# A change to a kernel

A Trainium2 kernel in raw Bass. Each change is traced through the code before it is run; then its result is given, and at the end why.

## The inputs

From the reference program:

~~~python
D_MODEL = 1024
BATCH = 1
SEQ = 256
DEPTH = 1
GDN_HEADS = 8
GDN_DK = 128
GDN_DV = 128
GDN_CONV = 4
GDN_CHUNK = 64
NSA_HEADS = 8
NSA_GROUPS = 2
NSA_DH = 128
CMP_BLOCK = 32
CMP_STRIDE = 16
CMP_HIDDEN = 256
SEL_BLOCK = 64
SEL_TOPN = 16
WINDOW = 512
NSA_Q_BLOCK = 32
FORCE_BONUS = 1000.0
REL_BUCKETS = 32
REL_MAX_DIST = 1024
FFN_HIDDEN = ((8 * D_MODEL + 3 * 256 - 1) // (3 * 256)) * 256
NORM_EPS = 1e-6
GDN_QK_W = GDN_HEADS * GDN_DK
GDN_V_W = GDN_HEADS * GDN_DV
NSA_W = NSA_HEADS * NSA_DH
NSA_KV_W = NSA_GROUPS * NSA_DH
IN_SPLITS = (GDN_QK_W, GDN_QK_W, GDN_V_W, GDN_V_W, GDN_HEADS, GDN_HEADS,
             NSA_W, 6 * NSA_KV_W, 3 * NSA_HEADS, 2 * D_MODEL)
IN_WIDTH = sum(IN_SPLITS)
kernel_name = "hybrid_gdn_nsa_gated_merge_swiglu"
_drawn_inputs = setup_inputs
def setup_inputs(seed: int = 0) -> dict:
    key = jax.random.key(seed)
    ks = jax.random.split(key, 21)
    L = DEPTH
    f32 = jnp.float32
    def nrm(k, shape, scale):
        return jax.random.normal(k, shape, f32) * scale
    dt = jnp.exp(jax.random.uniform(ks[5], (L, GDN_HEADS), f32, math.log(1e-3), math.log(1e-1)))
    return {
        "x": nrm(ks[0], (BATCH, SEQ, D_MODEL), 1.0),
        "norm1_w": 1.0 + nrm(ks[1], (L, D_MODEL), 0.02),
        "w_in": nrm(ks[2], (L, D_MODEL, IN_WIDTH), D_MODEL ** -0.5),
        "conv_w": nrm(ks[3], (L, GDN_CONV, 2 * GDN_QK_W + GDN_V_W), GDN_CONV ** -0.5),
        "a_log": jnp.log(jax.random.uniform(ks[4], (L, GDN_HEADS), f32, 1.0, 16.0)),
        "dt_bias": dt + jnp.log(-jnp.expm1(-dt)),
        "gdn_norm_w": 1.0 + nrm(ks[6], (L, GDN_DV), 0.02),
        "cmp_pe": nrm(ks[7], (L, 2, CMP_BLOCK, NSA_DH), 0.02),
        "cmp_w1": nrm(ks[8], (L, 2, CMP_BLOCK * NSA_DH, CMP_HIDDEN), (CMP_BLOCK * NSA_DH) ** -0.5),
        "cmp_w2": nrm(ks[9], (L, 2, CMP_HIDDEN, NSA_DH), CMP_HIDDEN ** -0.5),
        "q_norm_w": 1.0 + nrm(ks[10], (L, NSA_DH), 0.02),
        "k_norm_w": 1.0 + nrm(ks[11], (L, 3, NSA_DH), 0.02),
        "rel_bias": nrm(ks[12], (REL_BUCKETS, NSA_HEADS), 0.5),
        "w_proj_a": nrm(ks[13], (L, GDN_V_W, D_MODEL), GDN_V_W ** -0.5),
        "w_proj_b": nrm(ks[14], (L, NSA_W, D_MODEL), NSA_W ** -0.5),
        "w_out": nrm(ks[15], (L, D_MODEL, D_MODEL), D_MODEL ** -0.5),
        "norm2_w": 1.0 + nrm(ks[16], (L, D_MODEL), 0.02),
        "w_gate": nrm(ks[17], (L, D_MODEL, FFN_HIDDEN), D_MODEL ** -0.5),
        "w_up": nrm(ks[18], (L, D_MODEL, FFN_HIDDEN), D_MODEL ** -0.5),
        "w_down": nrm(ks[19], (L, FFN_HIDDEN, D_MODEL), FFN_HIDDEN ** -0.5),
    }
def setup_inputs(seed=0):
    import zlib
    import numpy as np
    out = dict(_drawn_inputs(seed))
    spreads = {}
    factors = {'norm1_w': 4.28,
     'gdn_norm_w': 8.0,
     'cmp_pe': 43.521,
     'q_norm_w': 8.0,
     'k_norm_w': 8.0,
     'norm2_w': 13.517,
     'rel_bias': 4.98}
    for name, (base, spread) in spreads.items():
        noise = np.random.default_rng([zlib.crc32(name.encode()), seed]).standard_normal(out[name].shape)
        drawn = base * np.exp(spread * noise) if base else spread * noise
        out[name] = jnp.asarray(drawn.astype(out[name].dtype))
    for name, factor in factors.items():
        out[name] = (out[name] * factor).astype(out[name].dtype)
    return out
~~~

## The kernel

This version passes the check below. Parts that the changes do not touch are left out, as marked.

~~~python
import math
from contextlib import ExitStack
import concourse.bass as bass
import numpy as np
from concourse import mybir
D_MODEL, SEQ = 1024, 256
HEADS, DH = 8, 128
GROUPS = 2
CMP_BLOCK, CMP_STRIDE, CMP_HIDDEN = 32, 16, 256
NCMP = SEQ // CMP_STRIDE - CMP_BLOCK // CMP_STRIDE + 1
CONV = 4
REL_BUCKETS, REL_MAX_DIST = 32, 1024
FFN = ((8 * D_MODEL + 3 * 256 - 1) // (3 * 256)) * 256
EPS = 1e-6
P = 128
TT = SEQ // P
KT = D_MODEL // P
CW = 256
LEVELS = int(math.log2(P))
# ... lines 20 to 28 left out
ROW_N1, ROW_N2, ROW_GDN, ROW_QN, ROW_KN, ROW_PE = 0, KT, 2 * KT, 2 * KT + 1, 2 * KT + 2, 2 * KT + 5
NROWS = ROW_PE + 2 * CMP_BLOCK
# ... lines 31 to 37 stand in the diff
    out += [("wo", i) for i in range(4)]
    nf = FFN // P
# ... lines 40 to 45 left out
CHUNKS = weight_chunks()
AT = {k: n for n, k in enumerate(CHUNKS)}
# ... lines 48 to 58 left out
SPLIT = [n for n, (k, _) in enumerate(CHUNKS) if k not in UNSPLIT]
SPLIT_NO = {n: s for s, n in enumerate(SPLIT)}
LAST_OF_KIND = (("pb", 3),)
# ... lines 62 to 69 stand in the diff
NB = 4
GRING = 3
def stage_use(name, b):
# ... lines 73 to 101 stand in the diff
                 c_ident, c_upper, c_negmask, c_levels, c_onehot, c_rowvalid, bias_rows, sub_a, sub_d, sub_dt, out):
    f32, f32r, i32, u8 = mybir.dt.float32, mybir.dt.float32r, mybir.dt.int32, mybir.dt.uint8
    ALU, ACT, AX = mybir.AluOpType, mybir.ActivationFunctionType, mybir.AxisListType
    ctx = ExitStack()
    with ctx:
        KB = 1024
        base = 16512
        cursor = [base]
        def at(name, addr, shape, dt=f32):
            return nc.alloc_sbuf_tensor_at(name, shape, dt, offset=addr)
# ... lines 112 to 118 left out
        NRAW, NSPL = 3, 2
# ... lines 120 to 136 left out
        kT, qT, vT, kn, ET, AXb, ATb, Db, DTb = (ar(i, n) for i, n in enumerate(
# ... lines 138 to 154 left out
        g_hi = [ar(8, f"g_hi{i}", (P, SEQ), f32r, off=i * KB) for i in range(4)]
        g_lo = [ar(8, f"g_lo{i}", (P, SEQ), f32r, off=(4 + i) * KB) for i in range(4)]
        out_sb = ar(1, "out_sb", (P, TT, D_MODEL))
# ... lines 158 to 164 stand in the diff
        sub_t = at("sub_t", z_at + 6 * KB, [P, SUB * SUB])
        sub_tt = at("sub_tt", z_at + 7 * KB, [P, SUB * SUB])
# ... lines 167 to 169 left out
        vs, vw = own("vs", [P, TT, GROUPS, DH]), own("vw", [P, TT, GROUPS, DH])
        sc_at = take(4 * KB)
        sc = [at(f"sc{i}", sc_at + i * 2 * KB, [P, 2, SEQ]) for i in range(2)]
        sub_x = at("sub_x", sc_at + 2 * KB, [P, 512])
# ... lines 174 to 179 stand in the diff
        rows_b = at("rows_b", sc_at + 512, [NROWS, P])
        wsm = at("wsm", sc_at + KB, [P, KT, NSMALL])
        wsm_hi = at("wsm_hi", pt_at, [P, KT, NSMALL], f32r)
# ... lines 183 to 187 left out
        vc = at("vc", cursor[0] - KB, [P, DH])
# ... lines 189 to 200 left out
        col = {n: own("c_" + n, [P, HEADS, TT]) for n in (
# ... lines 202 to 215 left out
        def sem(name):
            return ctx.enter_context(nc.semaphore(name))
# ... lines 218 to 223 left out
        x_in, vec_in, ident_in, const_in, levels_in, small_in, misc_in = sem("x_in"), sem("vec_in"), sem("ident_in"), sem("const_in"), sem("levels_in"), sem("small_in"), sem("misc_in")
# ... lines 225 to 227 left out
        ones_set, relb_set, d_init = sem("ones_set"), sem("relb_set"), sem("d_init")
        dve_step, act_step = sem("dve_step"), sem("act_step")
        pre_pe, pre_dve, pre_act = sem("pre_pe"), sem("pre_dve"), sem("pre_act")
        xss, xn_done = sem("xss"), sem("xn_done")
        tr_ready, h_hi_done, h_lo_done = sem("tr_ready"), sem("h_hi_done"), sem("h_lo_done")
        conv_acc, conv_done, conv_sq, colsum = (sem(n) for n in ("conv_acc", "conv_done", "conv_sq", "colsum"))
        cols_ready, rk_ready, rq_ready, rn_ready = sem("cols_ready"), sem("rk_ready"), sem("rq_ready"), sem("rn_ready")
        g_mm = sem("g_mm")
        g_out = [sem(f"g_out{i}") for i in range(GRING)]
        et_ready, kf_ready, ss_ready, on_ready = (sem(n) for n in (
            "et_ready", "kf_ready", "ss_ready", "on_ready"))
# ... lines 239 to 244 stand in the diff
        flat_done = sem("flat_done")
        m_pe, m_out = sem("m_pe"), sem("m_out")
        hid_raw, hid_mm, hid_th, hid_done, pc_s, pc_e = (sem(n) for n in ("hid_raw", "hid_mm", "hid_th", "hid_done", "pc_s", "pc_e"))
        l_mm, s_done, e_done, p_done, t_mm, t_out, v_mm, v_out = (sem(n) for n in (
            "l_mm", "s_done", "e_done", "p_done", "t_mm", "t_out", "v_mm", "v_out"))
        ya_hi_done, ya_lo_done, yb_hi_done, yb_lo_done = (sem(n) for n in ("ya_hi_done", "ya_lo_done", "yb_hi_done", "yb_lo_done"))
        mg_done, pa_done, pb_read, mix_done, mix_hi_done, mix_lo_done = (sem(n) for n in (
            "mg_done", "pa_done", "pb_read", "mix_done", "mix_hi_done", "mix_lo_done"))
        gside, uside = sem("gside"), sem("uside")
        x1_rstd, rows_mm, rows_out, dn_last = sem("x1_rstd"), sem("rows_mm"), sem("rows_out"), sem("dn_last")
        x1_done, gsum_done, usum_done, sg_done, gu_done, g_hi_done, g_lo_done, fin = (sem(n) for n in (
# ... lines 256 to 302 left out
        def wait_use(eng, name, b):
            u = stage_use(name, b)
# ... lines 305 to 310 stand in the diff
            return col[name][:, 2 * b:2 * b + 2, :].rearrange("p h t -> p (h t)")
        def wide_col(name, b):
            return pcol(name, b).unsqueeze(2).to_broadcast([P, 4, P])
        block = ctx.enter_context(nc.Block())
        @block.sync
        def _(sp):
            sp.dma_start(x_sb[:], x[0].rearrange("(t p) d -> p t d", p=P)).then_inc(x_in, 16)
            sp.dma_start(ident[:], c_ident).then_inc(ident_in, 16)
            def load_chunk(n):
# ... lines 320 to 326 left out
                for where, src in chunk_source(n):
                    r = raw[n % NRAW]
                    dst = r[:, :, where] if where is not None else r[:].rearrange("p k c -> p (k c)").rearrange("p (k c) -> p k c", k=2)
# ... lines 330 to 348 left out
        def _(pool):
# ... lines 350 to 352 left out
            nc.gpsimd.memset(relb[:], 1.0).then_inc(relb_set, 1)
# ... lines 354 to 360 stand in the diff
            pool.wait_ge(hi_done, 1)
            nc.gpsimd.tensor_tensor(w_lo[0][:, KT // 2:, :], raw[0][:, KT // 2:, :], w_hi[0][:, KT // 2:, :].bitcast(f32),
                                    ALU.subtract).then_inc(first_lo, 1)
            for k in range(8):
# ... lines 365 to 367 left out
                src = (kT if k < 4 else qT)[:, 4 * (k % 4):4 * (k % 4) + 4, :]
                nc.gpsimd.tensor_tensor(csq[k % 4][:].rearrange("p a (t c) -> p (a t) c", t=TT), src, src, ALU.mult).then_inc(conv_sq, 1)
            pool.dma_start(levels[:], c_levels).then_inc(levels_in, 16)
            pool.wait_ge(conv_done, 12)
            pool.wait_ge(csum_mm, 2)
# ... lines 373 to 393 stand in the diff
            pool.dma_start(sub_d, sub_t[:]).then_inc(sub_back, 16)
# ... lines 395 to 397 left out
            pool.wait_ge(d_init, 2)
# ... lines 399 to 404 stand in the diff
        @block.scalar
        def _(act):
            count = [0]
            def link(ins):
                count[0] += 1
                ins.then_inc(act_step, 1)
                act.wait_ge(act_step, count[0])
# ... lines 412 to 418 left out
            def split_hi(n):
                if n not in SPLIT_NO:
                    return
                s = SPLIT_NO[n]
                act.wait_ge(raw_in[n % NRAW], 16 * loads_before(n))
                if s >= NSPL:
                    act.wait_ge(half_done, 2 * SPLIT[s - NSPL] + 2)
                nc.scalar.activation(w_hi[s % NSPL][:], raw[n % NRAW][:], ACT.Copy).then_inc(hi_done, 1)
# ... lines 427 to 446 left out
                nc.scalar.activation(small_ch[:], ps[7][0:NSMALL, 0:SEQ], ACT.Copy).then_inc(small_raw, 1)
# ... lines 448 to 454 stand in the diff
                act.wait_ge(cols_ready, 2)
                nc.scalar.activation(col["eg"][:], col["gc"][:], ACT.Exp)
                nc.scalar.activation(col["kf"][:], col["gl"][:], ACT.Exp)
                nc.scalar.activation(col["beta"][:], small[:, :, HEADS:2 * HEADS].rearrange("p t h -> p h t"), ACT.Tanh, scale=0.5)
                nc.scalar.activation(gates[:], small[:, :, 2 * HEADS:], ACT.Tanh, scale=0.5).then_inc(pre_act, 1)
            def evacuate(n):
# ... lines 461 to 477 left out
                if kind in ("gk", "gq", "gv"):
# ... lines 479 to 484 left out
                    for a in range(2):
                        ins = nc.scalar.activation(cacc[k % 2][:, a, :], bank[:, a, :], ACT.Copy, scale=tap(k, a, CONV - 1))
# ... lines 487 to 505 left out
                elif kind in ("vs", "vw"):
                    dst = vs if kind == "vs" else vw
# ... lines 508 to 518 left out
            def evacuate_late(n):
# ... lines 520 to 529 left out
                elif kind == "gu":
                    act.wait_ge(gu_done, i + 1)
                    if i >= 4:
                        act.wait_ge(half_done, 2 * AT["dn", (i - 4) // 2] + 1 + i % 2)
                    nc.scalar.activation(g_hi[i % 4][:], gu[i % 2][:], ACT.Copy).then_inc(g_hi_done, 1)
            def conv_step(k):
                    act.wait_ge(conv_acc, k + 1)
                    dst = (kT, qT, vT)[k // 4][:, 4 * (k % 4):4 * (k % 4) + 4, :]
                    nc.scalar.activation(dst, cacc[k % 2][:].rearrange("p a (t c) -> p (a t) c", t=TT), ACT.Silu).then_inc(conv_done, 1)
            def gdn(name):
                for b in range(NB):
                    u = stage_use(name, b)
                    bank, done = gdn_ps[u % GRING], g_out[u % GRING]
                    b4 = bank[:].rearrange("p (q c) -> p q c", q=4)
# ... lines 544 to 551 stand in the diff
                    elif name == "w0":
                        act.wait_ge(g_mm, u + 1)
                        link(nc.scalar.activation(problems(AXb, b)[:, 0:4:2, :], b4[:, 0:2, :], ACT.Copy))
                        nc.scalar.activation(problems(Db, b)[:, 1:4:2, :], b4[:, 2:4, :], ACT.Copy, scale=-1.0).then_inc(done, 1)
                    elif name == "v1":
                        act.wait_ge(g_mm, u + 1)
                        link(nc.scalar.activation(problems(AXb, b)[:, 1:4:2, :], b4[:, 0:2, :], ACT.Copy))
                        for hh in range(2):
                            h = 2 * b + hh
                            ins = nc.scalar.activation(problems(Db, b)[:, 2 * hh + 1, :], b4[:, 2 + hh, :], ACT.Copy,
# ... lines 562 to 569 left out
            def misc(m):
                if m in (TURN_KS, TURN_KW):
                    act.wait_ge(m_pe, m + 1)
                    j = 0 if m == TURN_KS else 1
                    dst = (ksT, kwT)[j][:].rearrange("p g (t c) -> p t g c", t=TT)
# ... lines 575 to 623 left out
            for n in range(len(CHUNKS) + 1):
# ... lines 625 to 627 left out
                else:
                    conv_phase = n <= FIRST_STAGE_SLOT
                    if not conv_phase and n != AT["gu", 1]:
# ... lines 631 to 637 stand in the diff
                        evacuate(n - 1)
                    if CHUNKS[n - 1] not in LAST_OF_KIND:
# ... lines 640 to 653 left out
                if n == AT["mga", 1]:
                    act.wait_ge(zs_done, 4 + NB)
# ... lines 656 to 661 stand in the diff
                    for name in slot_stages(n, half):
                        gdn(name)
                    if n - 1 in (AT["cmpk", 3], AT["cmpv", 3]) and half == 1:
# ... lines 665 to 669 left out
                if n == AT["pa", 0]:
                    act.wait_ge(g_mm, NB * len(STAGES))
# ... lines 672 to 677 left out
        def _(dve):
            count = [0]
            def link(ins):
                count[0] += 1
                ins.then_inc(dve_step, 1)
                dve.wait_ge(dve_step, count[0])
            def split_lo(n):
                if n not in SPLIT_NO:
                    return
                s = SPLIT_NO[n]
                dve.wait_ge(raw_in[n % NRAW], 16 * loads_before(n))
                dve.wait_ge(hi_done, s + 1)
                nc.vector.tensor_tensor(w_lo[s % NSPL][:], raw[n % NRAW][:], w_hi[s % NSPL][:].bitcast(f32),
                                        ALU.subtract).then_inc(lo_done, 1)
# ... lines 692 to 738 left out
                dve.wait_ge(pre_act, 1)
                nc.vector.tensor_tensor(wsm_lo[:], wsm[:], wsm_hi[:].bitcast(f32), ALU.subtract).then_inc(pre_dve, 1)
# ... lines 741 to 747 stand in the diff
                nc.vector.tensor_tensor(col["t0"][:], col["t1"][:], col["t2"][:], ALU.min).then_inc(cols_ready, 1)
                link(nc.vector.tensor_scalar(col["t1"][:], col["t1"][:], 0.0, None, ALU.max))
            def small_gates():
                dve.wait_ge(pre_act, 2)
                link(nc.vector.tensor_tensor(col["t1"][:], col["t1"][:], col["t0"][:], ALU.add))
                nc.vector.scalar_tensor_tensor(col["g"][:], col["t1"][:], -1.0, par[:, 0, :].unsqueeze(2).to_broadcast([P, HEADS, TT]), ALU.mult, ALU.mult).then_inc(pre_dve, 1)
            def decay_factors():
                dve.wait_ge(pre_pe, 5)
                link(nc.vector.tensor_copy(col["gc"][:].rearrange("p h t -> p (h t)"), ps[7][:, 384:400]))
                nc.vector.tensor_tensor(col["gl"][:].rearrange("p h t -> p (h t)"), ps[7][:, 400:416],
                                        col["gc"][:].rearrange("p h t -> p (h t)"), ALU.subtract).then_inc(cols_ready, 1)
# ... lines 759 to 761 left out
                nc.vector.tensor_scalar(col["nbeta"][:], col["beta"][:], -1.0, None, ALU.mult)
                nc.vector.tensor_scalar(gates[:], gates[:], 0.5, 0.5, ALU.mult, ALU.add)
                link(nc.vector.tensor_tensor(col["kf"][:, :, 1], col["beta"][:, :, 1], col["eg"][:, :, 1], ALU.mult))
            def conv(k):
                dve.wait_ge(copied, k + 1)
                step = [0, 0]
                for j in range(CONV - 1):
                    for a in range(2):
                        acc, src = cacc[k % 2][:, a, :], cin[k % 2]
                        if j:
                            dve.wait_ge(dve_step, step[a])
                        ins = nc.vector.scalar_tensor_tensor(acc, src[:, a, j:j + SEQ], tap(k, a, j), acc, ALU.mult, ALU.add)
                        if (j, a) == (CONV - 2, 1):
                            ins.then_inc(conv_acc, 1)
                        else:
                            count[0] += 1
                            step[a] = count[0]
                            ins.then_inc(dve_step, 1)
# ... lines 780 to 785 left out
            def gdn(name):
                for b in range(NB):
# ... lines 788 to 794 stand in the diff
                        for q in range(4):
                            ins = nc.vector.scalar_tensor_tensor(problems(ET, b)[:, q, :], b4[:, q, :], pcol("gc", b)[:, q:q + 1],
                                                                 negmask[:], ALU.subtract, ALU.add)
                        ins.then_inc(done, 1)
                        if b == NB - 1:
                            stage_columns()
                    elif name == "kt":
                        nc.vector.tensor_tensor(problems(kn, b), b4, wide_col("rk", b), ALU.mult).then_inc(done, 1)
# ... lines 803 to 814 stand in the diff
                            dve.wait_ge(levels_in, 16)
                        c = level_columns(name)
                        m = levels[:, l + (LEVELS if name[0] == "Z" else 0), c].unsqueeze(1).to_broadcast([P, 4, c.stop - c.start])
                        nc.vector.copy_predicated(problems(Db if name[0] == "Y" else DTb, b)[:, :, c], m, b4[:, :, c]).then_inc(done, 1)
                    elif name == "s1":
                        link(nc.vector.tensor_copy(problems(Db, b)[:, 0:4:2, :], b4[:, 0:2, :]))
                        nc.vector.tensor_tensor(problems(kT, b)[:, 0:4:2, :], b4[:, 2:4, :],
                                                pcol("rq", b)[:, 0:4:2].unsqueeze(2).to_broadcast([P, 2, P]), ALU.mult).then_inc(done, 1)
                    elif name == "o1":
                        nc.vector.tensor_tensor(problems(kT, b)[:, 1:4:2, :], b4[:, 0:2, :], problems(Db, b)[:, 1:4:2, :],
                                                ALU.add).then_inc(done, 1)
                        wait_use(dve, "o1", b)
                        nc.vector.tensor_tensor(problems(kT, b)[:, 1:4:2, :], problems(kT, b)[:, 1:4:2, :],
                                                pcol("rq", b)[:, 1:4:2].unsqueeze(2).to_broadcast([P, 2, P]), ALU.mult).then_inc(o_ready, 1)
                    elif name == "ot":
                        dve.wait_ge(zs_done, 4)
                        z = zsT[:, 2 * b:2 * b + 2, :].rearrange("p h (t c) -> p (h t) c", t=TT)
# ... lines 832 to 839 stand in the diff
                view = lambda t, o, *dims: bass.AP(t[:].tensor, o, [[t.shape[1], P]] + [list(d) for d in dims])
                down = SUB + 1
                dve.wait_ge(sub_in, 16)
# ... lines 843 to 861 stand in the diff
                            ins = nc.vector.tensor_reduce(view(sub_t, low(f), (SUB, n), (1, n)), view(sub_x, j * n ** 3, (n * n, n), (n, n), (1, n)),
                                                          AX.X, ALU.add)
                        if n == 8 and left is sub_t:
                            ins.then_inc(solved, 1)
# ... lines 866 to 868 left out
                nc.vector.tensor_copy(view(sub_tt, 0, (SUB, SUB), (1, SUB)), view(sub_t, 0, (1, SUB), (SUB, SUB))).then_inc(solved, 1)
# ... lines 870 to 876 left out
            def flatten(c):
# ... lines 878 to 884 left out
                for r in range(2):
                    for g in range(GROUPS):
                        src = cmp_raw[:, c, g, :].rearrange("p (n j) -> p j n", j=CMP_STRIDE)[:, :, r:r + NCMP]
# ... lines 888 to 895 left out
            def misc(m):
# ... lines 897 to 905 left out
                elif m == TURN_LC:
# ... lines 907 to 927 left out
                    for t in range(TT):
                        ins = nc.vector.tensor_tensor(by_t[:, t], by_t[:, t], g0[:, t, :, :, 0], ALU.mult)
# ... lines 930 to 1002 left out
            for n in range(len(CHUNKS) + 1):
# ... lines 1004 to 1006 left out
                else:
                    if n > FIRST_STAGE_SLOT and n != AT["gu", 1]:
                        evacuate(n - 1)
                    if CHUNKS[n - 1] in LAST_OF_KIND:
                        evacuate_late(n - 1)
# ... lines 1012 to 1018 stand in the diff
                    if CHUNKS[n - 1][0] == "wo" and n < AT["gu", 0]:
                        i = CHUNKS[n - 1][1]
# ... lines 1021 to 1043 left out
                if n == 7:
                    dve.wait_ge(csum_tr, 1)
                    inverse_norm("rk", head_sums, 1.0, EPS, 1.0).then_inc(rk_ready, 1)
                    dve.wait_ge(rk_ready, 1)
                if n == 11:
                    dve.wait_ge(csum_tr, 2)
                    inverse_norm("rq", head_sums, 1.0, EPS, DH ** -0.5).then_inc(rq_ready, 1)
                    dve.wait_ge(rq_ready, 1)
# ... lines 1052 to 1057 stand in the diff
                        solve_diagonal()
                    if half == 1 and n - 1 in (AT["cmpk", 3], AT["cmpv", 3]):
                        hidden(0 if n - 1 == AT["cmpk", 3] else 1)
                    if half == 0:
                        if n == AT["ks", 0]:
# ... lines 1063 to 1069 stand in the diff
                        if n == AT["kw", 0] + 1:
                            keys(1)
                        if n == AT["kc", 0] + 1:
# ... lines 1073 to 1092 left out
        def _(pe):
# ... lines 1094 to 1112 left out
            transpose(ps[7][:, 0:CONV * 24], rows_a[:], CONV * 24).then_inc(pre_pe, 1)
# ... lines 1114 to 1120 stand in the diff
                pe.wait_ge(pre_dve, 4)
                for k in range(KT):
# ... lines 1123 to 1133 left out
            def half_chunk(n, half):
                kind, i = CHUNKS[n]
                if n in SPLIT_NO:
                    s = SPLIT_NO[n]
                    hi, lo = w_hi[s % NSPL], w_lo[s % NSPL]
# ... lines 1139 to 1239 left out
            def gdn(name):
                for b in range(NB):
# ... lines 1242 to 1246 left out
                    b4 = gdn_ps[u % GRING][:].rearrange("p (q c) -> p q c", q=4)
                    p4 = lambda t: problems(t, b)
                    mm = lambda q, lhsT, rhs, start=True, stop=True: pe.matmul(b4[:, q, :], lhsT, rhs, start=start, stop=stop)
                    if name == "row":
# ... lines 1251 to 1253 left out
                        for q in range(4):
                            last = mm(q, pcol("g", b)[:, q:q + 1].to_broadcast([P, P]), upper[:])
                    elif name in ("kt", "vt"):
# ... lines 1257 to 1297 stand in the diff
                        pe.wait_ge(kf_ready, b + 1)
# ... lines 1299 to 1302 left out
                    elif name == "s1":
                        wait_use(pe, "w0", b)
                        wait_use(pe, "kq", b)
# ... lines 1306 to 1320 left out
                    last.then_inc(g_mm, 1)
            def misc(m):
# ... lines 1323 to 1328 left out
                        last = transpose(log_ps[:, q * P:(q + 1) * P], key_tok[:, j, q, :])
# ... lines 1330 to 1335 stand in the diff
                                             start=(a == 0), stop=(a == 1))
                elif m == W2_V:
# ... lines 1338 to 1351 left out
                elif m in (TURN_LC, TURN_PC):
                    for b in range(2 * TT):
                        src = sc[0][:].rearrange("p a c -> p (a c)")[:, b * P:(b + 1) * P] if m == TURN_LC else pc[:, b].rearrange("p c n -> p (c n)")
                        last = transpose(log_ps[:, b * P:(b + 1) * P], src)
                last.then_inc(m_pe, 1)
            def unit(i):
# ... lines 1358 to 1378 left out
                if i >= 3:
# ... lines 1380 to 1387 left out
                    rows = slice(32 * (h // 2), 32 * (h // 2) + kk)
# ... lines 1389 to 1470 left out
~~~

## The check

Each version is built for the chip and then run in the instruction-level simulator with its race detector on. The run must end, and the outputs must be finite and agree with the reference within bounds. A version can fail by a data race, a semaphore race, a deadlock, NaN or inf, wrong values, a read of memory that it has not written, or a refusal by the build. The simulator fills memory that was never written with NaN and refuses most reads of bytes that still belong to an earlier tile.

## Change 1, to the kernel above

~~~diff
--- before.py
+++ after.py
@@ -31,7 +31,8 @@
 def weight_chunks():
     out = [("gk", i) for i in range(4)] + [("gq", i) for i in range(4)] + [("gv", i) for i in range(4)]
     out += [("kc", 0), ("vc", 0), ("cmpk", 0), ("cmpk", 1), ("nq", 0), ("nq", 1), ("cmpk", 2), ("nq", 2), ("nq", 3), ("cmpk", 3)]
-    out += [("ks", 0), ("kw", 0)] + [("cmpv", i) for i in range(4)] + [("vs", 0), ("vw", 0)] + [("gz", i) for i in range(4)]
+    out += [("ks", 0), ("kw", 0), ("cmpv", 0), ("vs", 0), ("cmpv", 1), ("vw", 0), ("cmpv", 2), ("gz", 0), ("cmpv", 3)]
+    out += [("gz", i) for i in range(1, 4)]
     out += [("mga", 0), ("mga", 1), ("pa", 0), ("mga", 2), ("pa", 1), ("mga", 3), ("pa", 2), ("pa", 3)]
     for i in range(4):
         out += [("mgb", i), ("pb", i)]
@@ -62,8 +63,7 @@
 SUB = 16
 NSUB = P // SUB
 FIRST_LEVEL = int(math.log2(SUB))
-STAGES = ["row", "kt", "vt", "knT", "gram", "kq", "m1t", "at"]
-BEFORE_SOLVE, SOLVE_AFTER, SOLVE_GAP = len(STAGES), 5, 15
+STAGES = ["row", "kt", "vt", "knT", "gram", "kq"]
 for _l in range(FIRST_LEVEL, LEVELS):
     STAGES += [f"X{_l}"] + ([f"Y{_l}", f"T{_l}"] if _l < LEVELS - 1 else [f"Z{_l}"])
 STAGES += ["w0", "s1", "v1", "o1", "ot"]
@@ -73,29 +73,30 @@
     return NB * STAGES.index(name) + b
 FIRST_STAGE_SLOT = AT["gv", 3] + 1
 UNITS = [(h, t) for h in range(HEADS) for t in range(TT)]
-FIRST_UNIT_SLOT = AT["gz", 1]
+FIRST_UNIT = 2 * AT["gz", 2] + 1
+STAGE_AT = {("kc", 0, 1): "row", ("vc", 0, 0): "kt", ("vc", 0, 1): "vt", ("cmpk", 0, 0): "knT", ("cmpk", 0, 1): "gram", ("cmpk", 1, 0): "kq",
+            ("cmpv", 0, 0): "X4", ("vs", 0, 0): "Y4", ("vs", 0, 1): "T4", ("cmpv", 1, 0): "X5", ("vw", 0, 0): "Y5", ("vw", 0, 1): "T5",
+            ("cmpv", 2, 0): "X6", ("gz", 0, 0): "Z6", ("gz", 0, 1): "w0", ("cmpv", 3, 0): "s1", ("gz", 1, 0): "v1", ("gz", 1, 1): "o1",
+            ("mga", 0, 1): "ot"}
 def slot_stages(n, half):
-    if (n, half) == (AT["mga", 0], 1):
-        return ["ot"]
-    i = 2 * (n - FIRST_STAGE_SLOT) + half - 1
-    if BEFORE_SOLVE <= i < BEFORE_SOLVE + SOLVE_GAP:
-        return []
-    i -= SOLVE_GAP if i >= BEFORE_SOLVE else 0
-    return [STAGES[i]] if 0 <= i < len(STAGES) - 1 else []
-EARLY_SPLIT = {AT["nq", 1]: AT["nq", 2], AT["nq", 3]: AT["ks", 0]}
+    where = CHUNKS[n] + (half,) if n < len(CHUNKS) else None
+    return [STAGE_AT[where]] if where in STAGE_AT else []
+EARLY_SPLIT = {AT["nq", 1]: AT["nq", 2], AT["nq", 3]: AT["ks", 0], AT["kw", 0]: AT["vs", 0],
+               AT["vs", 0]: AT["vw", 0], AT["vw", 0]: AT["gz", 0], AT["gz", 0]: AT["gz", 1]}
+LATE_IN_SLOT = (AT["vs", 0], AT["vw", 0], AT["gz", 0])
 def slot_splits(n):
     if n in EARLY_SPLIT:
         return [EARLY_SPLIT[n]]
     return [] if n + 1 in EARLY_SPLIT.values() else [n + 1]
 def slot_solves(n, half):
-    return 2 * (n - FIRST_STAGE_SLOT) + half - 1 == BEFORE_SOLVE + SOLVE_AFTER
+    return (n, half) == (AT["nq", 1], 0)
 W2_K, TURN_KC, TURN_KS, LOGITS_C, TURN_KW, TURN_LC, TURN_PC, W2_V = range(8)
-MISC_SLOTS = {W2_K: (AT["kw", 0], 0), TURN_KC: (AT["cmpv", 0], 0), TURN_KS: (AT["cmpv", 0], 1), LOGITS_C: (AT["cmpv", 1], 0),
-              TURN_KW: (AT["cmpv", 1], 1), TURN_LC: (AT["vs", 0], 0), TURN_PC: (AT["vw", 0], 0), W2_V: (AT["vw", 0], 1)}
+MISC_SLOTS = {W2_K: (AT["kw", 0], 0), TURN_KC: (AT["cmpv", 0], 0), TURN_KS: (AT["cmpv", 0], 1), LOGITS_C: (AT["vs", 0], 0),
+              TURN_KW: (AT["vs", 0], 1), TURN_LC: (AT["vw", 0], 1), TURN_PC: (AT["gz", 0], 1), W2_V: (AT["gz", 2], 0)}
 def slot_misc(n, half):
     return [m for m, where in MISC_SLOTS.items() if where == (n, half)]
 def slot_units(n, half):
-    i = 2 * (n - FIRST_UNIT_SLOT) + half
+    i = 2 * n + half - FIRST_UNIT
     return [i] if 0 <= i < len(UNITS) + 3 else []
 def hybrid_block(nc, x, norm1_w, w_in, conv_w, a_log, dt_bias, gdn_norm_w, cmp_pe, cmp_w1, cmp_w2,
                  q_norm_w, k_norm_w, rel_bias, w_proj_a, w_proj_b, w_out, norm2_w, w_gate, w_up, w_down,
@@ -158,7 +159,6 @@
         pmix = ar(8, "pmix", (P, 2, SEQ))
         z_at = cursor[0]
         zsT = own("zsT", [P, HEADS, SEQ])
-        cmp2 = at("cmp2", z_at, [P, 2, 2, DH])
         kc = at("kc", z_at + 2 * KB, [NCMP, GROUPS, DH])
         pc = at("pc", z_at + 3 * KB, [P, 2 * TT, 4, 32])
         sub_m = at("sub_m", z_at + 5 * KB, [P, SUB * SUB])
@@ -174,6 +174,7 @@
         pt_at = take(4 * KB)
         pt = [at(f"pt{i}", pt_at + i * 2 * KB, [P, 4, P]) for i in range(2)]
         sc.append(ar(1, "sc2", (P, 2, SEQ)))
+        cmp2 = at("cmp2", pt_at + 2 * KB, [P, 2, 2, DH])
         hid = at("hid", pt_at, [P, 2, 2, 32])
         hid_tok = at("hid_tok", pt_at + KB, [P, CW])
         rows_a = at("rows_a", sc_at, [CONV * 24, P])
@@ -239,6 +240,8 @@
         sub_out, sub_in, solved, sub_back, diag_in = (sem(n) for n in (
             "sub_out", "sub_in", "solved", "sub_back", "diag_in"))
         small_raw, small_mm = sem("small_raw"), sem("small_mm")
+        ss_fold = sem("ss_fold")
+        cmp2_in, et_scaled, kb_ready = sem("cmp2_in"), sem("et_scaled"), sem("kb_ready")
         o_ready, of_ready, zt, zs_done = sem("o_ready"), sem("of_ready"), sem("zt"), sem("zs_done")
         nq_sq = sem("nq_sq")
         key_in, key_n = sem("key_in"), sem("key_n")
@@ -305,6 +308,11 @@
             eng.wait_ge(g_out[u % GRING], u // GRING + 1)
         def level_columns(name):
             return {f"X{LEVELS - 1}": slice(0, P // 2), f"Z{LEVELS - 1}": slice(P // 2, P)}.get(name, slice(0, P))
+        def level_tiles(l):
+            s = 2 << l
+            if l < LEVELS - 1:
+                return [(slice(s * d, s * d + s),) * 2 for d in range(P // s)]
+            return [(slice(0, P // 2), slice(P // 2, P))]
         def problems(t, b):
             return t[:, 4 * b:4 * b + 4, :]
         def pcol(name, b):
@@ -354,7 +362,6 @@
             pool.wait_ge(relb_set, 1)
             pool.dma_start(relb[0:REL_BUCKETS, :], rel_bias).then_inc(misc_in, 16)
             pool.dma_start(onehot[:], c_onehot).then_inc(misc_in, 16)
-            pool.dma_start(cmp2[:], cmp_w2[0].rearrange("c (k p) d -> p c k d", p=P)).then_inc(misc_in, 16)
             pool.dma_start(rowvalid[:], c_rowvalid).then_inc(misc_in, 16)
             pool.dma_start(par[:, 0, :], a_log[0:1, :].to_broadcast([P, HEADS])).then_inc(misc_in, 16)
             pool.dma_start(par[:, 1, :], dt_bias[0:1, :].to_broadcast([P, HEADS])).then_inc(misc_in, 16)
@@ -373,21 +380,28 @@
             pool.wait_ge(ident_in, 16)
             pool.wait_ge(pre_dve, 3)
             pool.dma_start(bias_rows, bias_v[:].unsqueeze(1).to_broadcast([HEADS, 32, 384])).then_inc(bias_out, 16)
-            nc.gpsimd.memset(Db[:], 0.0).then_inc(d_init, 1)
-            nc.gpsimd.memset(DTb[:], 0.0).then_inc(d_init, 1)
+            for b in range(NB):
+                pool.wait_ge(et_ready, b + 1)
+                nc.gpsimd.tensor_tensor(problems(ET, b), problems(ET, b), wide_col("rk", b), ALU.mult).then_inc(et_scaled, 1)
+            for b in range(NB):
+                wait_use(pool, "kt", b)
+                nc.gpsimd.tensor_tensor(problems(AXb, b), problems(kn, b), wide_col("nbeta", b), ALU.mult).then_inc(kb_ready, 1)
             pool.wait_ge(bias_out, 16)
             for a in range(4):
                 pool.dma_start(bias_g[32 * a:32 * a + 32, :, :],
                                bass.AP(bias_rows.tensor, P - 1 - 32 * a, [[383, 32], [384 * 32, HEADS], [1, SEQ]])).then_inc(bias_in, 16)
+            pool.dma_start(cmp2[:], cmp_w2[0].rearrange("c (k p) d -> p c k d", p=P)).then_inc(cmp2_in, 16)
+            nc.gpsimd.memset(Db[:], 0.0).then_inc(d_init, 1)
+            nc.gpsimd.memset(DTb[:], 0.0).then_inc(d_init, 1)
             for b in range(NB):
-                pool.wait_ge(g_mm, stage_use("knT", b) + 1)
+                pool.wait_ge(kb_ready, b + 1)
                 nc.gpsimd.tensor_tensor(problems(kn, b), problems(kn, b), wide_col("kf", b), ALU.mult).then_inc(kf_ready, 1)
             rows = lambda t, s: t[s * SUB:(s + 1) * SUB, :, s * SUB:(s + 1) * SUB]
             cells = lambda d, s: bass.AP(d.tensor, s * 16 * SUB * SUB, [[SUB, SUB], [SUB * SUB, 16], [1, SUB]])
             for b in range(NB):
-                wait_use(pool, "m1t", b)
+                wait_use(pool, "gram", b)
             for s in range(NSUB):
-                pool.dma_start(cells(sub_a, s), rows(AXb, s)).then_inc(sub_out, 16)
+                pool.dma_start(cells(sub_a, s), rows(ATb, s)).then_inc(sub_out, 16)
             pool.wait_ge(sub_out, 16 * NSUB)
             pool.dma_start(sub_m[:], sub_a).then_inc(sub_in, 16)
             pool.wait_ge(solved, 1)
@@ -399,6 +413,13 @@
             for s in range(NSUB):
                 pool.dma_start(rows(Db, s), cells(sub_d, s)).then_inc(diag_in, 16)
                 pool.dma_start(rows(DTb, s), cells(sub_dt, s)).then_inc(diag_in, 16)
+            pool.wait_ge(ss_ready, NB)
+            for level in range(7):
+                w = DH >> (level + 1)
+                if level:
+                    pool.wait_ge(ss_fold, level)
+                to = kn[:, :, 0:w] if w > 1 else col["ss"][:].rearrange("p h t -> p (h t)").unsqueeze(2)
+                nc.gpsimd.tensor_tensor(to, kn[:, :, 0:w], kn[:, :, w:2 * w], ALU.add).then_inc(ss_fold, 1)
             for b in range(NB):
                 pool.wait_ge(of_ready, 1)
                 nc.gpsimd.tensor_tensor(problems(kT, b), problems(kT, b), wide_col("of", b), ALU.mult).then_inc(on_ready, 1)
@@ -448,7 +469,7 @@
             def small_gates():
                 act.wait_ge(cols_ready, 1)
                 link(nc.scalar.activation(col["t0"][:], col["t0"][:], ACT.Exp))
-                act.wait_ge(misc_in, 96)
+                act.wait_ge(misc_in, 80)
                 nc.scalar.activation(par[:, 0, :], par[:, 0, :], ACT.Exp)
                 nc.scalar.activation(col["t0"][:], col["t0"][:], ACT.Ln, bias=ones[:, 0:1]).then_inc(pre_act, 1)
             def decay_factors():
@@ -544,8 +565,8 @@
                     if name == "row":
                         act.wait_ge(done, u // GRING + 1)
                         nc.scalar.activation(problems(ET, b), problems(ET, b), ACT.Exp).then_inc(et_ready, 1)
-                    elif name in ("knT", "at") or name[0] in "XT":
-                        dst = {"k": kT, "a": ATb, "X": AXb, "T": DTb}[name[0]]
+                    elif name == "knT" or name[0] in "XT":
+                        dst = {"k": ATb, "X": AXb, "T": DTb}[name[0]]
                         act.wait_ge(g_mm, u + 1)
                         c = level_columns(name)
                         nc.scalar.activation(problems(dst, b)[:, :, c], b4[:, :, c], ACT.Copy).then_inc(done, 1)
@@ -631,7 +652,7 @@
                         evacuate(n - 1)
                     if CHUNKS[n - 1] in LAST_OF_KIND:
                         evacuate_late(n - 1)
-                    if n + 1 < len(CHUNKS):
+                    if n + 1 < len(CHUNKS) and n not in LATE_IN_SLOT:
                         for m in slot_splits(n):
                             split_hi(m)
                     if conv_phase or n == AT["gu", 1]:
@@ -656,6 +677,9 @@
                     for b in range(NB):
                         nc.scalar.activation(ya_hi[:, 2 * b:2 * b + 2, :], zsT[:, 2 * b:2 * b + 2, :], ACT.Copy).then_inc(ya_hi_done, 1)
                 for half in range(2):
+                    if half == 1 and n in LATE_IN_SLOT:
+                        for m in slot_splits(n):
+                            split_hi(m)
                     if n - 1 in (AT["cmpk", 3], AT["cmpv", 3]) and half == 0:
                         act.wait_ge(half_done, 2 * n)
                         nc.scalar.activation(hid_tok[:], ps[6][:, 0:CW], ACT.Copy).then_inc(hid_raw, 1)
@@ -741,7 +765,7 @@
             def small_columns():
                 dve.wait_ge(small_mm, 1)
                 link(nc.vector.tensor_copy(small[:].rearrange("p t c -> p (t c)"), ps[7][:, 256:256 + TT * NSMALL]))
-                dve.wait_ge(misc_in, 96)
+                dve.wait_ge(misc_in, 80)
                 a = small[:, :, 0:HEADS].rearrange("p t h -> p h t")
                 link(nc.vector.tensor_tensor(col["t1"][:], a, par[:, 1, :].unsqueeze(2).to_broadcast([P, HEADS, TT]), ALU.add))
                 link(nc.vector.tensor_scalar(col["t2"][:], col["t1"][:], -1.0, None, ALU.mult))
@@ -788,7 +812,7 @@
                     u = stage_use(name, b)
                     bank, done = gdn_ps[u % GRING], g_out[u % GRING]
                     b4 = bank[:].rearrange("p (q c) -> p q c", q=4)
-                    mine = name in ("row", "kt", "vt", "gram", "kq", "m1t", "s1", "o1", "ot") or name[0] in "YZ"
+                    mine = name in ("row", "kt", "vt", "gram", "kq", "s1", "o1", "ot") or name[0] in "YZ"
                     if mine:
                         dve.wait_ge(g_mm, u + 1)
                     if name == "row":
@@ -803,12 +827,10 @@
                     elif name == "vt":
                         nc.vector.tensor_tensor(problems(vT, b), b4, wide_col("beta", b), ALU.mult).then_inc(done, 1)
                     elif name == "gram":
-                        dve.wait_ge(et_ready, b + 1)
-                        nc.vector.tensor_tensor(problems(AXb, b), b4, problems(ET, b), ALU.mult).then_inc(done, 1)
+                        dve.wait_ge(et_scaled, b + 1)
+                        nc.vector.tensor_tensor(problems(ATb, b), b4, problems(ET, b), ALU.mult).then_inc(done, 1)
                     elif name == "kq":
                         nc.vector.tensor_tensor(problems(ET, b), b4, problems(ET, b), ALU.mult).then_inc(done, 1)
-                    elif name == "m1t":
-                        nc.vector.tensor_tensor(problems(AXb, b), b4, wide_col("nbeta", b), ALU.mult).then_inc(done, 1)
                     elif name[0] in "YZ":
                         l = int(name[1:])
                         if l == FIRST_LEVEL and b == 0:
@@ -832,8 +854,7 @@
                         nc.vector.scalar_tensor_tensor(z, b4, zw[:], z, ALU.mult, ALU.mult).then_inc(zs_done, 1)
             def output_factor():
                 f = lambda n: col[n][:].rearrange("p h t -> p (h t)")
-                dve.wait_ge(ss_ready, NB)
-                link(nc.vector.tensor_reduce(f("ss"), kn[:], AX.X, ALU.add))
+                dve.wait_ge(ss_fold, 7)
                 link(nc.vector.tensor_scalar(f("t1"), f("ss"), 1.0 / DH, EPS, ALU.mult, ALU.add))
                 rsqrt(f("of"), f("t1"), f("t2"), of_ready)
             def solve_diagonal():
@@ -843,19 +864,20 @@
                 link(nc.vector.memset(sub_t[:], 0.0))
                 link(nc.vector.memset(view(sub_t, 0, (down, SUB)), 1.0))
                 four = (4 * down, 4)
-                link(nc.vector.tensor_copy(view(sub_t, SUB, four), view(sub_m, SUB, four)))
+                link(nc.vector.tensor_copy(view(sub_t, SUB, four), view(sub_m, 1, four)))
                 for r in (2, 3):
                     link(nc.vector.tensor_tensor(view(sub_x, 0, (r * r, 4), (r, r), (1, r)), view(sub_t, 0, four, (1, r), (SUB, r)),
-                                                 view(sub_m, r * SUB, four, (0, r), (1, r)), ALU.mult))
+                                                 view(sub_m, r, four, (0, r), (SUB, r)), ALU.mult))
                     link(nc.vector.tensor_reduce(view(sub_t, r * SUB, four, (1, r)), view(sub_x, 0, (r * r, 4), (r, r), (1, r)), AX.X, ALU.add))
                 for n in (4, 8):
                     firsts = range(0, SUB, 2 * n)
                     low = lambda f: f * down + n * SUB
                     for left in (sub_m, sub_t):
                         for j, f in enumerate(firsts):
-                            lo = low(f) if left is sub_m else (f + n) * down
+                            lo = f * down + n if left is sub_m else (f + n) * down
                             ro = f * down if left is sub_m else low(f)
-                            ins = nc.vector.tensor_tensor(view(sub_x, j * n ** 3, (n * n, n), (n, n), (1, n)), view(left, lo, (SUB, n), (0, n), (1, n)),
+                            r, c = (1, SUB) if left is sub_m else (SUB, 1)
+                            ins = nc.vector.tensor_tensor(view(sub_x, j * n ** 3, (n * n, n), (n, n), (1, n)), view(left, lo, (r, n), (0, n), (c, n)),
                                                           view(sub_t, ro, (0, n), (1, n), (SUB, n)), ALU.mult)
                         link(ins)
                         for j, f in enumerate(firsts):
@@ -1012,7 +1034,7 @@
                     if n == AT["gu", 0]:
                         h_low(KT, ROW_N2, (KT - 2, KT - 1))
                     if n + 1 < len(CHUNKS):
-                        for m in slot_splits(n):
+                        for m in () if n in LATE_IN_SLOT else slot_splits(n):
                             split_lo(m)
                     if n == AT["gu", 1]:
                         evacuate(n - 1)
@@ -1052,6 +1074,9 @@
                 for half in range(2):
                     if (n, half) == (FIRST_STAGE_SLOT, 0):
                         conv(n - 1)
+                    if half == 1 and n in LATE_IN_SLOT:
+                        for m in slot_splits(n):
+                            split_lo(m)
                     for name in slot_stages(n, half):
                         gdn(name)
                     if slot_solves(n, half):
@@ -1063,7 +1088,7 @@
                             dve.wait_ge(colsum, 4)
                             inverse_norm("rn", ps[7][:, 0:16], 1.0 / DH, EPS, 1.0).then_inc(rn_ready, 1)
                             dve.wait_ge(rn_ready, 1)
-                        if n == AT["gz", 1]:
+                        if n == AT["gz", 2]:
                             output_factor()
                         if n == AT["ks", 0] + 1:
                             keys(0)
@@ -1114,7 +1139,7 @@
             transpose(ps[7][:, P:P + NROWS], rows_b[:], NROWS).then_inc(pre_pe, 1)
             pe.wait_ge(xn_done, TT)
             to_channels(xn_sb, range(KT))
-            pe.wait_ge(misc_in, 96)
+            pe.wait_ge(misc_in, 80)
             pe.matmul(ps[6][0:HEADS, 0:384], relb[:], onehot[:], start=True, stop=True).then_inc(pre_pe, 1)
             def small_columns():
                 pe.wait_ge(pre_act, 1)
@@ -1257,41 +1282,41 @@
                         pe.wait_ge(conv_done, b + 1 + (8 if name == "vt" else 0))
                         for q in range(4):
                             last = transpose(b4[:, q, :], p4(kT if name == "kt" else vT)[:, q, :])
-                    elif name in ("knT", "m1t", "at", "ot") or name[0] == "T":
+                    elif name in ("knT", "ot") or name[0] == "T":
                         if name[0] == "T":
                             src, before = Db, f"Y{name[1:]}"
                         else:
-                            src, before = {"knT": (kn, "kt"), "m1t": (AXb, "gram"), "at": (AXb, "m1t"), "ot": (kT, None)}[name]
+                            src, before = (AXb, None) if name == "knT" else (kT, None)
                         if before:
                             wait_use(pe, before, b)
                         else:
-                            pe.wait_ge(on_ready, b + 1)
+                            pe.wait_ge(kb_ready if name == "knT" else on_ready, b + 1)
                         for q in range(4):
                             last = transpose(b4[:, q, :], p4(src)[:, q, :])
                     elif name in ("gram", "kq"):
                         wait_use(pe, "knT", b)
                         for q in range(4):
-                            last = mm(q, p4(kT)[:, q, :], p4(kT if name == "gram" else qT)[:, q, :])
+                            last = mm(q, p4(kT)[:, q, :], p4(ATb if name == "gram" else qT)[:, q, :])
                     elif name[0] == "X":
                         l = int(name[1:])
                         if l == FIRST_LEVEL:
                             pe.wait_ge(diag_in, 32 * NSUB)
                         else:
                             wait_use(pe, f"Y{l - 1}", b)
-                        c = level_columns(name)
                         for q in range(4):
-                            last = pe.matmul(b4[:, q, c], p4(ATb)[:, q, :], p4(Db)[:, q, c], start=True, stop=True)
+                            for i, o in level_tiles(l):
+                                last = pe.matmul(b4[o, q, i], p4(ATb)[i, q, o], p4(Db)[i, q, i], start=True, stop=True)
                     elif name[0] in "YZ":
                         l = int(name[1:])
                         wait_use(pe, f"X{l}", b)
                         if l > FIRST_LEVEL:
                             wait_use(pe, f"T{l - 1}", b)
                         for q in range(4):
-                            if name[0] == "Y":
-                                last = mm(q, p4(DTb)[:, q, :], p4(AXb)[:, q, :])
-                            else:
-                                c = level_columns(name)
-                                last = pe.matmul(b4[:, q, c], p4(AXb)[:, q, :], p4(DTb)[:, q, c], start=True, stop=True)
+                            for i, o in level_tiles(l):
+                                if name[0] == "Y":
+                                    last = pe.matmul(b4[o, q, i], p4(DTb)[o, q, o], p4(AXb)[o, q, i], start=True, stop=True)
+                                else:
+                                    last = pe.matmul(b4[i, q, o], p4(AXb)[o, q, i], p4(DTb)[o, q, o], start=True, stop=True)
                     elif name == "w0":
                         wait_use(pe, f"Z{LEVELS - 1}", b)
                         wait_use(pe, "vt", b)
@@ -1330,6 +1355,7 @@
                 elif m == W2_K:
                     pe.wait_ge(hid_done, 1)
                     pe.wait_ge(rk_ready, 1)
+                    pe.wait_ge(cmp2_in, 16)
                     for g in range(GROUPS):
                         for a in range(2):
                             last = pe.matmul(log_ps[0:NCMP, g * DH:(g + 1) * DH], hid[:, 0, a, g * 16:g * 16 + NCMP], cmp2[:, 0, a, :],
~~~

### Trace

1. Hunks in order.
 - Chunk list: cmpv chunks interleaved with vs, vw, gz. Indices: kc 12, vc 13, cmpk0 14, cmpk1 15, nq1 17, ks 22, kw 23, cmpv0 24, vs 25, cmpv1 26, vw 27, cmpv2 28, gz0 29, cmpv3 30, gz1 31, gz2 32, gz3 33, mga0 34.
 - STAGES loses m1t and at; STAGE_AT, EARLY_SPLIT, LATE_IN_SLOT, solve, misc and unit slots move.
 - cmp2 moves from z_at to pt_at + 2 KB. New semaphores ss_fold, cmp2_in, et_scaled, kb_ready.
 - level_tiles added; X, Y, Z become small tiles.
 - Pool: cmp2 load leaves misc_in (96 becomes 80); ET scaled by rk; AXb = kn * nbeta; memsets later; sub_a taken from ATb; fold of kn into ss.
 - ACT, DVE, PE: knT goes to ATb, gram writes ATb, late splits, transposed indices in solve_diagonal, output_factor at gz2.

2. Stage numbering. `stage_use` is NB * index + b, so slots must follow STAGES. The list is row, kt, vt, knT, gram, kq, X4, Y4, T4, X5, Y5, T5, X6, Z6, w0, s1, v1, o1, ot: 19. STAGE_AT places them at (12,1), (13,0), (13,1), (14,0), (14,1), (15,0), (24,0), (25,0), (25,1), (26,0), (27,0), (27,1), (28,0), (29,0), (29,1), (30,0), (31,0), (31,1), (34,1). That is monotone with none missing, and the final g_mm is 76, matching `NB * len(STAGES)`.

3. Is any chunk split twice or never? slot 23 gives 25, 24 gives none, 25 gives 27, 26 none, 27 gives 29, 28 none, 29 gives 31, 30 none, 31 gives 32. The skipped chunks are cmpv; cmpk was skipped likewise around nq2 and ks, though the UNSPLIT line is left out. With NSPL = 2, split 27 waits for chunk 23's half_done of 48 at slot 25; 29 waits for chunk 25 (52) at slot 27; 31 waits for 27 at slot 29. Raw slots: 27, 29 and 31 reuse those of 24, 26 and 28, all earlier chunks. No wait points forward.

4. misc_in. Remaining loads on it: relb, onehot, rowvalid, two par rows, 5 * 16 = 80. The three printed waits now say 80. cmp2 gets cmp2_in, and W2_K waits `pe.wait_ge(cmp2_in, 16)`; W2_V follows on PE.

5. cmp2's bytes. It is 2*2*128*4 = 2048 B, so pt_at+2048..4096, equal to pt[1]. hid is 512 B at pt_at and hid_tok ends at 2048, so neither overlaps. wsm_hi is 8*40*4 = 1280 B. Where wsm_lo lies is left out; if it is there, its readers end before the row stage, which Pool has passed through `wait_use(pool, "kt", b)`. W2_V, the last reader, is at (32,0); unit 0 is at half 65 = (32,1) on the same in-order PE, and pt needs unit results.

6. zsT now starts filling early: gz0 is evacuated at slot 30 into z_at+0..2 KB. cmp2 left exactly that. gz1 fills 2..4 KB at slot 32; kc's last printed PE read is at 24 and pc is read by TURN_PC at (29,1), before gz1's matmuls. sub_m and sub_t lie at 5 KB and up and are finished long before slots 33 and 34.

7. Values of gram. kT is no longer replaced by normalised keys. knT transposes AXb = -beta kn, so ATb[d,n] = -beta_n kn[n,d]. gram gives k_raw[m] . (-beta_n kn[n]) and ET, scaled per partition m by rk, supplies the missing norm. The result is A transposed, which X wants as lhsT. kq multiplies raw kT with qT and the same scaled ET, so the norm enters once there also. The printed parts of the later stages use kT as a destination; the operands of w0 to o1 on PE are partly left out.

8. Ordering of these. Pool waits `et_ready` b+1, scales, increments et_scaled; DVE gram waits et_scaled b+1. rk was finished at slot 7, before row. nbeta precedes kt's completion on the strictly FIFO VectorE, as far as the printed lines show. AXb is guarded by kb_ready on PE. kn is multiplied by kf after kb_ready, which covers its only remaining printed earlier reader. gram's DVE write of ATb follows g_mm for the same b, so the PE read is over.

9. Solve. sub_m now holds A transposed: A[r,c] at 16c + r. First row: `view(sub_m, 1, four)` is 17*4k + 1 = A[4k+1,4k]. For r = 2, offset r with step SUB over j gives A[4k+2,4k+j]. For n = 8, f = 0: lo = 8, row step 1, column step 16 gives A[8+row,col]. All correct. Pool waits gram for every b before the copies; DVE reaches the solve at (17,0), three slots after gram at (14,1), and Pool needs nothing later first.

10. Small tiles. l = 4: four 32-wide tiles at 0, 32, 64, 96; l = 5: two 64-wide; l = 6: i = 0:64, o = 64:128. X writes b4[o,q,i] from ATb[i,q,o] and Db[i,q,i], both on the same partitions; Y contracts over o; Z contracts over o and writes i. Do untouched PSUM parts matter? ACT copies them into AXb, but Y and Z read only the tiles; copy_predicated masks the rest. The banks were filled by the earlier full stages, so those bytes are written.

11. Could the row tiles collide? The Trainium skill's PSUM page reports the collision for different row tiles into one bank and quadrant, while quoting a vendor warning by bank. In X4 tile d writes quadrant d; different q with one d share a row tile. At l = 6 there is one row position in each of X6 and Z6. Starts at 0/32/64/96 are legal on the TensorE page. All matmuls use start and stop, so no partial sum can be cleared.

12. X4's ATb wait: `diag_in` 32*8 = 256 follows solved, sub_in and the Pool's gram waits for every b. Memsets are ordered by `d_init, 2` before the diagonal DMAs.

13. The fold: w = 64, 32, 16, 8, 4, 2, 1, seven increments; each waits for the previous; the last writes col ss as [P,16,1]. DVE waits 7 at slot 32, after o1 at (31,1). GpSimd touches SBUF only.

14. misc order by m: (23,0), (24,0), (24,1), (25,0), (25,1), (27,1), (29,1), (32,0), increasing, so m_pe counts agree. hidden(1) at (31,1) precedes W2_V. Units run halves 65 to 83, ending in slot 41; pb0 is chunk 43. The lines that split yb are left out.

15. Nothing printed fails. The riskiest new access is the cmp2 load over pt[1], ordered before by Pool's kt and bias_out waits and at its reader by `pe.wait_ge(cmp2_in, 16)`. Residual doubt lies in aliases and waits in left-out lines. The forecast is a pass.

Verdict before the run: it passes the check (chance of passing: 77 in 100).

### Result

The version passed the check. It also gave the right result on a Trainium2 chip.

## Why change 1 passed

A near version deadlocked:

~~~text
DeadlockException: Deadlock detected!
simulate(): machine quiescent with 11 timeline(s) still parked — deadlock:
  Core 0: DVE is stuck at I-1703 (TensorTensor, kernel.py:770): misc_in (Sem116) is 80 and must be >= 96. Everything found on this core that adds to it has run; PL I-485 (DMACopy, kernel.py:367) is the last in program order.
  Core 0: PE is stuck at I-3423 (EventSemaphore, just before kernel.py:1121): hi_done (Sem103) is 6 and must be >= 7. ACT I-688 (Activation, kernel.py:447) would add 1, but comes 6 instructions after I-681, where ACT is stuck; 72 more instructions would add to it.
[cut]
~~~

From that version to this one:

~~~diff
--- before.py
+++ after.py
@@ -470,5 +470,5 @@
                 act.wait_ge(cols_ready, 1)
                 link(nc.scalar.activation(col["t0"][:], col["t0"][:], ACT.Exp))
-                act.wait_ge(misc_in, 96)
+                act.wait_ge(misc_in, 80)
                 nc.scalar.activation(par[:, 0, :], par[:, 0, :], ACT.Exp)
                 nc.scalar.activation(col["t0"][:], col["t0"][:], ACT.Ln, bias=ones[:, 0:1]).then_inc(pre_act, 1)
@@ -766,5 +766,5 @@
                 dve.wait_ge(small_mm, 1)
                 link(nc.vector.tensor_copy(small[:].rearrange("p t c -> p (t c)"), ps[7][:, 256:256 + TT * NSMALL]))
-                dve.wait_ge(misc_in, 96)
+                dve.wait_ge(misc_in, 80)
                 a = small[:, :, 0:HEADS].rearrange("p t h -> p h t")
                 link(nc.vector.tensor_tensor(col["t1"][:], a, par[:, 1, :].unsqueeze(2).to_broadcast([P, HEADS, TT]), ALU.add))
~~~

The change moves the cmp2 load off `misc_in`: the removed line ended in `.then_inc(misc_in, 16)`, and the new one ends in `.then_inc(cmp2_in, 16)`. Five loads remain on `misc_in` (relb, onehot, rowvalid and the two par rows), so it can reach 5 * 16 = 80 and no more. Every wait that counted six loads had to fall with it. Three printed waits did: `pe.wait_ge(misc_in, 80)`, `act.wait_ge(misc_in, 80)` and `dve.wait_ge(misc_in, 80)`. W2_K, which reads cmp2, has its own `pe.wait_ge(cmp2_in, 16)`.

The near version kept 96 on ACT and DVE. Its message names the DVE one: I-1703 needs `misc_in` >= 96, has 80, and everything that adds to it has run. The semaphore rises by 16 per load, by the code and by the Trainium skill's DMA page, so the sixth 16 could not come.

PE's stop at `hi_done` is likely a consequence: the add it needs sits behind ACT's stop at I-681. ACT is likely held at `cols_ready`, which DVE raises only after its wait. ACT's own 96 would have held it next; that was not run alone.

The rule is from the code and the message: a wait may not exceed the sum of the increments that reach it. The pass and the chip run agree.

The trace in hindsight. The forecast was right. Step 4 decided it: five loads, 5 * 16 = 80, three waits at 80, and `cmp2_in` for the moved load. Step 15 ranked the cmp2 bytes as riskiest, while the near version failed on the count that step 4 had closed.

Step 9 is false in "three slots after gram at (14,1)": from half 29 to half 34 is five halves, two and a half slots. The order still holds.

The pass settles step 3's left-out UNSPLIT line, step 5's guess about wsm_lo, step 7's left-out operands and step 14's left-out yb splits, as far as the check goes. Step 11's row-tile doubt is settled for these tiles by the chip run.

To carry over. When a load is moved from a shared counting semaphore to one of its own, recount the increments left on the old one and check the wait on every engine, then check that the moved load's reader waits on the new one.
